# A change to a kernel

A Trainium2 kernel in Tile for eight cores. Each change is traced through the code before it is run; then its result is given, and at the end why.

## The inputs

From the reference program:

~~~python
D_MODEL = 1024
BATCH = 1
SEQ = 1024
DEPTH = 1
MIX_WIDTH = D_MODEL
SB_WIDTH = MIX_WIDTH // 2
SB_HEAD_DIM = 64
SB_HEADS = SB_WIDTH // SB_HEAD_DIM
HG_WIDTH = MIX_WIDTH - SB_WIDTH
HG_HEAD_DIM = 128
HG_HEADS = HG_WIDTH // HG_HEAD_DIM
D_FF = 2816
Q_BLOCK = 128
HG_CHUNK = 64
EPS = 1e-6
IN_WIDTHS = (SB_WIDTH, SB_WIDTH, SB_WIDTH, HG_WIDTH, HG_WIDTH, HG_WIDTH, HG_WIDTH)
IN_COLS = sum(IN_WIDTHS)
IN_SPLITS = tuple(int(s) for s in np.cumsum(IN_WIDTHS)[:-1])
kernel_name = "hybrid_stickbreak_hgrn2_macaron"
_drawn_inputs = setup_float32
def setup_float32(seed: int = 0) -> dict:
    key = jax.random.key(0)
    ks = jax.random.split(key, 20)
    f32 = jnp.float32
    def normal(k, shape, scale):
        return jax.random.normal(k, shape, f32) * scale
    def gain(k, shape):
        return 1.0 + 0.02 * jax.random.normal(k, shape, f32)
    return {
        "x": jax.random.normal(ks[0], (BATCH, SEQ, D_MODEL), f32),
        "ffn1_norm": gain(ks[1], (DEPTH, D_MODEL)),
        "ffn1_w_gate": normal(ks[2], (DEPTH, D_MODEL, D_FF), D_MODEL ** -0.5),
        "ffn1_w_up": normal(ks[3], (DEPTH, D_MODEL, D_FF), D_MODEL ** -0.5),
        "ffn1_w_down": normal(ks[4], (DEPTH, D_FF, D_MODEL), D_FF ** -0.5),
        "mix_norm": gain(ks[5], (DEPTH, D_MODEL)),
        "w_in": normal(ks[6], (DEPTH, D_MODEL, IN_COLS), D_MODEL ** -0.5),
        "sb_out_norm": gain(ks[7], (DEPTH, SB_WIDTH)),
        "hg_lower_bound_logits": normal(ks[8], (DEPTH + 1, HG_WIDTH), 0.1),
        "hg_out_norm": gain(ks[9], (DEPTH, HG_WIDTH)),
        "w_out": normal(ks[10], (DEPTH, MIX_WIDTH, D_MODEL), MIX_WIDTH ** -0.5),
        "ffn2_norm": gain(ks[11], (DEPTH, D_MODEL)),
        "ffn2_w_gate": normal(ks[12], (DEPTH, D_MODEL, D_FF), D_MODEL ** -0.5),
        "ffn2_w_up": normal(ks[13], (DEPTH, D_MODEL, D_FF), D_MODEL ** -0.5),
        "ffn2_w_down": normal(ks[14], (DEPTH, D_FF, D_MODEL), D_FF ** -0.5),
        "final_norm": gain(ks[15], (D_MODEL,)),
    }
def setup_float32(seed=0):
    import zlib
    import numpy as np
    out = dict(_drawn_inputs(seed))
    spreads = {}
    factors = {'ffn1_norm': 5.615,
     'mix_norm': 3.328,
     'sb_out_norm': 5.211,
     'hg_lower_bound_logits': 8.0,
     'hg_out_norm': 8.0,
     'ffn2_norm': 8.0,
     'final_norm': 2.863}
    for name, (base, spread) in spreads.items():
        noise = np.random.default_rng([zlib.crc32(name.encode()), seed]).standard_normal(out[name].shape)
        drawn = base * np.exp(spread * noise) if base else spread * noise
        out[name] = __import__('jax').numpy.asarray(drawn.astype(out[name].dtype))
    for name, factor in factors.items():
        out[name] = (out[name] * factor).astype(out[name].dtype)
    return out
def setup_inputs():
    return {k: jnp.asarray(v).astype(jnp.bfloat16) for k, v in setup_float32(0).items()}
~~~

## The kernel

This version passes the check below. Parts that the changes do not touch are left out, as marked.

~~~python
import contextlib
import numpy as np
from concourse import mybir
import concourse.bass as bass
from concourse.libnrt import get_dma_mask_from_physical, logical_to_physical_core_id
from concourse.replica_groups import CoreAddress, get_cc_xor_peer_info
AF = mybir.ActivationFunctionType
ALU = mybir.AluOpType
AX = mybir.AxisListType
BF = mybir.dt.bfloat16
F32 = mybir.dt.float32
U16 = mybir.dt.uint16
PAIR = ("core_a", "core_b")
GROUP = [list(range(8))]
EPS = 1e-6
# ... lines 16 to 24 left out
def const_tables():
# ... lines 26 to 29 left out
    for L in LEVELS:
        same = (k // (2 * L)) == (q // (2 * L))
        k2, q2 = k % (2 * L) >= L, q % (2 * L) >= L
        masks.append(same & ~k2 & q2)
        tabs.append(same & ((k2 & q2 & (k <= q)) | (~k2 & ~q2 & (k > q))))
    masks.append(k == q)
# ... lines 36 to 38 left out
def kernel(tc, ins, outs):
    nc = tc.nc
    V, S, P, T, SY = nc.vector, nc.scalar, nc.gpsimd, nc.tensor, nc.sync
    out = outs[0]
    pid = nc.partition_id()
    par = pid % 2
# ... lines 45 to 48 left out
    def order(later, earlier):
        tc.add_manual_dep(
            later.ins, earlier.ins.name,
            mybir.DependencyInfo(mybir.DependencyClass.NoSync, mybir.DependencyReason.DATA),
            reason="order",
        )
    with contextlib.ExitStack() as es:
        cst = es.enter_context(tc.sbuf_pool(name="cst", bufs=1))
        wA = es.enter_context(tc.sbuf_pool(name="wA", bufs=17))
        wB = es.enter_context(tc.sbuf_pool(name="wB", bufs=14))
        big = es.enter_context(tc.sbuf_pool(name="big", bufs=1))
        rot = es.enter_context(tc.sbuf_pool(name="rot", bufs=2))
        psA = es.enter_context(tc.psum_pool(name="psA", bufs=2))
        psB = es.enter_context(tc.psum_pool(name="psB", bufs=4))
        dma_hist = []
        def wdma(out_ap, in_ap, depth):
            d = SY.dma_start(out=out_ap, in_=in_ap)
            if len(dma_hist) >= depth:
                tc.add_manual_dep(
                    d.ins, dma_hist[-depth].ins.name,
                    mybir.DependencyInfo(mybir.DependencyClass.Sync, mybir.DependencyReason.DATA),
                    reason="bounded prefetch",
                )
            dma_hist.append(d)
            return d
        def load_A(src, c0, w):
            t = wA.tile([128, 8, 256], BF, name="wa")
# ... lines 76 to 85 stand in the diff
            wdma(t[:, 0:nm, :], src[128 * m0:128 * (m0 + nm), n * 512:(n + 1) * 512].rearrange("(m p) c -> p m c", p=128), 3)
            return t
        def load_down(src, nk):
            return [[(load_B(src, m, min(2, nk - m), n)) for m in range(0, nk, 2)] for n in range(2)]
        xo = big.tile([128, 2, 1024], BF, name="xo", tag="tD")
        xr = ins["x"]
        SY.dma_start(out=xo[:, 0, :], in_=xr[0, 0:128, :])
        SY.dma_start(out=xo[:, 1, :], in_=xr[0, 128:256, :])
        grow = cst.tile([18, 128], BF, name="grow")
        S.dma_start(out=grow[0:8, :], in_=ins["ffn1_norm"][0].rearrange("(k p) -> k p", p=128))
# ... lines 96 to 102 stand in the diff
        P.affine_select(ident[:], onesB[:], pattern=[[1, 128]], compare_op=ALU.is_equal, fill=0.0, base=0, channel_multiplier=-1)
        onesF = cst.tile([128, 128], F32, name="onesF")
        V.memset(onesF[:], 1.0)
        identF = cst.tile([128, 128], F32, name="identF")
        P.affine_select(identF[:], onesF[:], pattern=[[1, 128]], compare_op=ALU.is_equal, fill=0.0, base=0, channel_multiplier=-1)
        mhalf = cst.tile([128, 1], F32, name="mhalf")
        V.memset(mhalf[:], -0.5)
        zero = cst.tile([128, 128], BF, name="zero")
        V.memset(zero[:], 0.0)
        epsc = cst.tile([128, 1], F32, name="epsc")
        V.memset(epsc[:], EPS)
        ident2 = cst.tile([128, 128], BF, name="ident2")
        g1, u1 = [], []
        for n, c0 in enumerate(range(0, 1408, 256)):
            w = min(256, 1408 - c0)
            if n == 0:
                gt, ut = load_A_halves((ins["ffn1_w_gate"][0], ins["ffn1_w_up"][0]), 0)
                g1.append(gt)
                u1.append(ut)
                continue
            g1.append(load_A(ins["ffn1_w_gate"][0], c0, w))
            u1.append(load_A(ins["ffn1_w_up"][0], c0, w))
            if n == 2:
                mark = dma_hist[-1]
        tabs = cst.tile([128, NT, 128], BF, name="tabs")
        masks = cst.tile([128, 9, 128], U16, name="masks")
        gb = cst.tile([128, 3, 1024], BF, name="gb")
        consts = [P.dma_start(out=tabs[:], in_=tabs_d[:]), P.dma_start(out=masks[:], in_=masks_d[:])]
        for n, nm in enumerate(("mix_norm", "ffn2_norm")):
            consts.append(P.dma_start(out=gb[:, n, :], in_=ins[nm][:, :].broadcast_to([128, 1024])))
        consts.append(P.dma_start(out=gb[:, 2, :], in_=ins["final_norm"][None, :].broadcast_to([128, 1024])))
        for c in consts:
            tc.add_manual_dep(c.ins, mark.ins.name, mybir.DependencyInfo(mybir.DependencyClass.Sync, mybir.DependencyReason.DATA), reason="later")
        tri, nones, cmask, sufx, incl, ones = (tabs[:, j, :] for j in range(6))
        lmat = [tabs[:, 6 + j, :] for j in range(7)]
        d1 = load_down(ins["ffn1_w_down"][0], 11)
        win = [None] * 14
        for b_ in (0, 1, 2, 3, 8, 9, 6, 7, 10, 11, 4, 5, 12, 13):
            win[b_] = load_A(ins["w_in"][0], 256 * b_, 256)
        wout = load_down(ins["w_out"][0], 8)
        g2, u2 = [], []
# ... lines 144 to 156 stand in the diff
            dg = rot.tile([128, 128], F32, name="dg")
            V.tensor_scalar(dg[:], identF[:], r, None, ALU.mult)
            rp = psB.tile([128, 128], F32, name="b1")
            T.matmul(rp[:], lhsT=onesF[:], rhs=dg[:], start=True, stop=True)
            V.tensor_copy(dst, rp[:])
        hT = big.tile([128, 8, 256], BF, name="hT", tag="tB")
        xtp = [psA.tile([128, 8, 128], BF, name=f"xtp{s}", tag="a2") for s in range(2)]
        for s in range(2):
            for k in range(8):
                T.transpose(xtp[s][:, k, :], xo[:, s, k * 128:(k + 1) * 128], ident[:])
        for s in range(2):
# ... lines 168 to 184 stand in the diff
        V.tensor_copy(gT[:, 8:18], gp2[:, 8:18])
        dl = cst.tile([128, 3], F32, name="dl")
        V.tensor_tensor(dl[:, 0:1], gT[:, 16:17], gT[:, 17:18], ALU.subtract)
        lbs = cst.tile([128, 2], F32, name="lbs")
        aT = big.tile([128, 11, 256], BF, name="aT", tag="tA")
        last_silu = None
        for m in range(11):
            gt, ut, o = g1[m // 2], u1[m // 2], (m % 2) * 128
            ps = psB.tile([128, 2, 256], F32, name="b1")
            for k in range(8):
                T.matmul(ps[:, 0, :], lhsT=gt[:, k, o:o + 128], rhs=hT[:, k, :], start=k == 0, stop=k == 7)
            for k in range(8):
                T.matmul(ps[:, 1, :], lhsT=ut[:, k, o:o + 128], rhs=hT[:, k, :], start=k == 0, stop=k == 7)
            sg = rot.tile([128, 256], F32, name="sg")
            us = rot.tile([128, 256], F32, name="us")
            V.tensor_tensor(sg[:], ps[:, 0, :], R1f, ALU.mult)
            last_silu = S.activation(sg[:], sg[:], AF.Silu)
            V.tensor_tensor(us[:], ps[:, 1, :], R1f, ALU.mult)
            last_mul = (P if m < 10 else V).tensor_tensor(aT[:, m, :], sg[:], us[:], ALU.mult)
            if m == 9:
# ... lines 205 to 220 stand in the diff
            with tc.collective(replica_groups=GROUP, shared_outs=[yr[n]], sems=1, stream=f"pair{n}") as cc:
                (sem,) = cc.sems
                for arm in tc.SwitchCoreId([mybir.EngineType.Pool]):
# ... lines 224 to 256 stand in the diff
            ps = psB.tile([128, 4, 128], F32, name="b1")
            for t in range(4):
                w, o = win[(c0 + 128 * t) // 256], (128 * t) % 256
                for k in range(8):
                    T.matmul(ps[:, t, :], lhsT=w[:, k, o:o + 128], rhs=h1T[:, k, :], start=k == 0, stop=k == 7)
            return ps
        def proj_N(c0):
            ps = psB.tile([128, 2, 256], F32, name="b1")
            for t in range(2):
                w = win[(c0 + 256 * t) // 256]
                for k in range(8):
                    T.matmul(ps[:, t, :], lhsT=h1T[:, k, :], rhs=w[:, k, :], start=k == 0, stop=k == 7)
            return ps
        s_qk = big.tile([64, 8, 256], BF, name="s_qk", tag="tC")
        for o, c0, sc in ((0, 0, 0.125), (128, 512, 1.0)):
            ps = proj_T(c0)
            for e in range(2):
                V.scalar_tensor_tensor(s_qk[:, e::2, o:o + 128], ps[64 * e:64 * e + 64, :, :], sc, Rm[64 * e:64 * e + 64, :].unsqueeze(1).broadcast_to([64, 4, 128]), ALU.mult, ALU.mult)
        r_qk = big.tile([64, 8, 256], BF, name="r_qk", tag="tB")
        with tc.collective(replica_groups=GROUP, shared_outs=[r_qk[:]], sems=1, stream="qk") as cc:
            (a,) = cc.sems
            i1 = cc.remote_dma_broadcast_einops(r_qk[:], s_qk[:], remote_sem=a, rearrange="R p S f -> S p R f")
            cc.wait_inc(a, i1, acquire=[r_qk[:]])
        early = [S.activation(dl[:, 1:2], dl[:, 0:1], AF.Softplus, scale=-1.0), S.activation(dl[:, 2:3], dl[:, 0:1], AF.Softplus)]
        for e_ in early:
            order(e_, last_silu)
        softplus = list(early)
        s_qf = big.tile([128, 4, 2, 256], BF, name="s_qf", tag="tD")
        fps = proj_T(2048)
        fx = rot.tile([128, 4, 128], F32, name="fx", bufs=1, tag="uq")
        V.tensor_tensor(fx[:], fps[:], Rm[:].unsqueeze(1).broadcast_to([128, 4, 128]), ALU.mult)
        softplus.append(S.activation(s_qf[:, :, 0, 128:256], fx[:], AF.Softplus, scale=-1.0))
        P.tensor_copy(s_qf[:, :, 1, 128:256], s_qf[:, :, 0, 128:256])
        qps = proj_T(1536)
        for e in range(2):
            V.tensor_tensor(s_qf[:, :, e, 0:128], qps[:], Rm[:].unsqueeze(1).broadcast_to([128, 4, 128]), ALU.mult)
        r_qf = big.tile([128, 8, 256], BF, name="r_qf", tag="tE")
        with tc.collective(replica_groups=GROUP, shared_outs=[r_qf[:]], sems=1, stream="qf") as cc:
# ... lines 295 to 315 stand in the diff
        sp = big.tile([128, off[8]], BF, name="sp", tag="tG")
        Rs = [big.tile([128, 768], BF, name="Rs0", tag="tH")]
        rest = big.tile([128, 1920], BF, name="Rs1", tag="tC")
        o = 0
        for j in range(1, 6):
            Rs.append(rest[:, o:o + 128 * (6 - j)])
            o += 128 * (6 - j)
        def pieces(w):
            return [(c, min(w, c + 512)) for c in range(0, w, 512)]
        def zmm(ps, j, lo, hi, start, stop):
            T.matmul(ps[:, lo:hi], lhsT=r_qk[:, j, 128:256], rhs=r_qk[:, j + lo // 128:j + hi // 128, 0:128], start=start, stop=stop)
        for j in range(7, -1, -1):
            w = 1024 - 128 * j
            zp = psA.tile([128, 1024], F32, name="zp", tag="a2")
            for lo, hi in pieces(w):
                zmm(zp, j, lo, hi, True, True)
            softplus.append(S.activation(sp[:, off[j]:off[j + 1]], zp[:, 0:w], AF.Softplus))
            V.tensor_tensor(sp[:, off[j]:off[j] + 128], sp[:, off[j]:off[j] + 128], cmask, ALU.mult)
            if 1 <= j <= 6:
                d = Rs[j - 1]
# ... lines 336 to 341 stand in the diff
        load6 = S.preload_act_table_set("natural_log_exp_and_others")
        for s_ in softplus:
            order(load6, s_)
        def act6(*a, **k):
            i = S.activation(*a, **k)
            order(i, load6)
            return i
        act6(lbs[:, 0:1], dl[:, 1:2], AF.Exp, scale=-1.0)
        act6(lbs[:, 1:2], dl[:, 2:3], AF.Exp, scale=-1.0)
# ... lines 351 to 376 stand in the diff
        pidf = cst.tile([128, 2], F32, name="pidf")
        V.memset(pidf[:, 0:1], 0.0)
        V.memset(pidf[:, 1:2], 1.0)
        V.tensor_copy(pf[:], pidf[:, bass.ds(par, 1)])
        def exp_sums(terms):
            ap = psB.tile([128, 4, 128], F32, name="b1")
            for c in range(4):
                for n, (l, mt) in enumerate(terms[c]):
                    T.matmul(ap[:, c, :], lhsT=l, rhs=mt, start=n == 0, stop=n == len(terms[c]) - 1)
            e = rot.tile([128, 512], BF, name="e", bufs=2)
            act6(e[:], ap[:].rearrange("p a b -> p (a b)"), AF.Exp)
            return e
        def halves(t, L):
            v = t.rearrange("p (n two l) -> p n two l", two=2, l=L)
            return v[:, :, 0, :], v[:, :, 1, :]
        def mul_halves(e, L):
            (o0, o1) = halves(e, L)
            (P if 4 <= L <= 64 else V).tensor_tensor(o0, o0, halves(kk[:], L)[0], ALU.mult)
            V.tensor_tensor(o1, o1, halves(q[:], L)[1], ALU.mult)
        def level(L):
            if L == 128:
                terms = [[(lo_[:, c, :], sufx if c % 2 == 0 else incl)] for c in range(4)]
            else:
                terms = [
                    [(lo_[:, 0, :], sufx), (lo_[:, 1, :], ones)],
                    [(lo_[:, 1, :], sufx)],
                    [(lo_[:, 2, :], incl)],
                    [(lo_[:, 3, :], incl), (lo_[:, 2, :], ones)],
# ... lines 405 to 415 left out
        def hg_exps(c):
            ap = psA.tile([128, 1024], F32, name="ap", tag="a2")
            T.matmul(ap[:, 0:512], lhsT=lo_[:, c, :], rhs=tabs[:, 6:10, :], start=True, stop=True)
            T.matmul(ap[:, 512:896], lhsT=lo_[:, c, :], rhs=tabs[:, 10:13, :], start=True, stop=True)
            act6(E[:, :, c, :], ap[:, 0:896].rearrange("p (a b) -> p a b", b=128), AF.Exp)
        kn = rot.tile([128, 4, 128], BF, name="kn", bufs=1)
        def hg_state():
            e = exp_sums([[(lff[:, c, :], sufx)] + [(lff[:, d, :], ones) for d in range(c + 1, 4)] for c in range(4)])
            V.tensor_tensor(e[:], e[:], kf[:], ALU.mult)
            ktp = psB.tile([128, 4, 128], BF, name="b1")
            for c in range(4):
                T.transpose(ktp[:, c, :], e[:, c * 128:(c + 1) * 128], ident[:])
            V.tensor_copy(kn[:], ktp[:])
        def hg_state2():
            sps = psB.tile([128, 128], F32, name="b1")
            for c in range(4):
                T.matmul(sps[:], lhsT=kn[:, c, :], rhs=r_i[:, c, :], start=c == 0, stop=c == 3)
            V.tensor_scalar(St[:], sps[:], pf[:], None, ALU.mult)
        def hg_qst():
            e = exp_sums([[(lo_[:, c, :], incl)] + [(lo_[:, d, :], ones) for d in range(c)] for c in range(4)])
            V.tensor_tensor(qst[:], e[:], q[:], ALU.mult)
        def hg_mul(li):
            mul_halves(E[:, li, :, :].rearrange("p a b -> p (a b)"), LEVELS[li])
        def hg_small(li):
            dps = psB.tile([128, 4, 128], F32, name="b1")
            for c in range(4):
                cs = slice(c * 128, (c + 1) * 128)
                lt, rt = (E[:, li, c, :], E[:, li, c, :]) if li < 7 else (kk[:, cs], q[:, cs])
                T.matmul(dps[:, c, :], lhsT=lt, rhs=rt, start=True, stop=True)
            V.copy_predicated(scd[:], masks[:, li + 1, :].unsqueeze(1).broadcast_to([128, 4, 128]), dps[:])
        def hg_256():
            qk = level(256)
            p_ = psB.tile([128, 2, 256], F32, name="b1")
            for c in range(2):
                T.matmul(p_[:, c, :], lhsT=qk[:, c * 128:(c + 1) * 128], rhs=qk[:, 256:512], start=True, stop=True)
            V.tensor_copy(s256[:], p_[:])
        def hg_128():
            qk = level(128)
            p_ = psB.tile([128, 2, 128], F32, name="b1")
            for c in range(2):
                T.matmul(p_[:, c, :], lhsT=qk[:, c * 256:c * 256 + 128], rhs=qk[:, c * 256 + 128:c * 256 + 256], start=True, stop=True)
            V.tensor_copy(s128[:], p_[:])
        ops = psB.tile([128, 8, 64], F32, name="b1")
        def attn_step(j):
            w = 1024 - 128 * j
            cp = psA.tile([128, 1024], F32, name="cp", tag="a2")
            for lo, hi in pieces(w):
                zmm(cp, j, lo, hi, True, False)
                T.matmul(cp[:, lo:hi], lhsT=tri, rhs=sp[:, off[j] + lo:off[j] + hi], start=False, stop=hi <= 128)
                r0 = max(lo, 256)
                if r0 < hi:
                    T.matmul(cp[:, r0:hi], lhsT=nones, rhs=Rs[j][:, r0 - 256:hi - 256], start=False, stop=lo > 0)
                if lo == 0 and hi > 128:
                    T.matmul(cp[:, 128:256], lhsT=nones, rhs=sp[:, off[j + 1]:off[j + 1] + 128], start=False, stop=True)
            wt = rot.tile([128, 1024], BF, name="wt", tag="rb")
            act6(wt[:, 0:w], cp[:, 0:w], AF.Exp)
            V.copy_predicated(wt[:, 0:128], masks[:, 0, :], zero[:])
            for i in range(j, 8):
                T.matmul(ops[:, i, :], lhsT=wt[:, (i - j) * 128:(i - j + 1) * 128], rhs=r_v[:, j, :], start=(j == 7), stop=(j == 0), skip_group_check=True)
        steps = {
            7: [lambda: hg_exps(0), lambda: hg_exps(1)],
            6: [lambda: hg_exps(2), lambda: hg_exps(3), hg_state],
            5: [lambda: hg_mul(0), hg_qst, lambda: hg_small(0)],
            4: [lambda: hg_mul(1), hg_256, lambda: hg_mul(2), lambda: hg_small(1)],
            3: [lambda: hg_mul(3), lambda: hg_small(2), hg_state2],
            2: [hg_128, lambda: hg_mul(4), lambda: hg_small(3)],
            1: [lambda: hg_mul(5), lambda: hg_small(4), lambda: hg_mul(6), lambda: hg_small(5)],
            0: [lambda: hg_small(6), lambda: hg_small(7)],
        }
        for j in range(7, -1, -1):
# ... lines 486 to 503 stand in the diff
            (a,) = cc.sems
            i1 = cc.remote_dma_broadcast_einops(r_o[:], s_o[:], remote_sem=a, rearrange="R p S f -> S p R f")
            cc.wait_inc(a, i1, acquire=[r_o[:]])
        s_h = big.tile([128, 8, 128], BF, name="s_h")
        zh = P.memset(s_h[:], 0.0)
        order(zh, last_pool)
        hps = psB.tile([128, 4, 128], F32, name="b1")
        mm = [(t, qst[:, t * 128:(t + 1) * 128], St[:]) for t in range(4)]
        mm += [(t, s128[:, t // 2, :], vo[:, t - 1, :]) for t in (1, 3)]
        mm += [(t, s256[:, c, (t - 2) * 128:(t - 1) * 128], vo[:, c, :]) for t in (2, 3) for c in range(2)]
        mm += [(t, scd[:, t, :], vo[:, t, :]) for t in range(4)]
# ... lines 515 to 521 stand in the diff
            (bb,) = cc.sems
# ... lines 523 to 533 stand in the diff
        for k in range(4):
            T.transpose(mtp[:, k, :], rof[:, k * 128:(k + 1) * 128], ident[:])
# ... lines 536 to 542 stand in the diff
        for k in range(4):
            ks = slice(k * 128, (k + 1) * 128)
            if k % 2 == 0:
                V.tensor_tensor(mh[:, k:k + 2, :], r_h[:, 2 * k:2 * k + 4:2, :], r_h[:, 2 * k + 1:2 * k + 4:2, :], ALU.add)
                V.tensor_tensor(mhb[:, k * 128:k * 128 + 256], mh[:, k:k + 2, :].rearrange("p a b -> p (a b)"), gs[:, k * 128:k * 128 + 256], ALU.mult)
            T.transpose(mtp[:, k, :], mhb[:, ks], ident[:])
            if k % 2 == 1:
# ... lines 550 to 564 stand in the diff
            ps = psB.tile([128, 2, 2, 128], F32, name="b1")
            for w, t in ((0, gt), (1, ut)):
                for e in range(2):
                    for k in range(8):
                        T.matmul(ps[:, w, e, :], lhsT=t[:, k, e * 128:(e + 1) * 128], rhs=h2T[:, k, :], start=k == 0, stop=k == 7)
            sg = rot.tile([128, 256], F32, name="sg")
            sg3 = sg[:].rearrange("p (a b) -> p a b", b=128)
# ... lines 572 to 599 stand in the diff
                phys = [logical_to_physical_core_id(base + r_, arm.node_id_4) for r_ in range(8)]
# ... lines 601 to 610 stand in the diff
                (SY if c % 2 else S).dma_start(out=out[0, c * 128:(c + 1) * 128, :], in_=fin[c - 1][:])
~~~

## The check

Each version is built for the chip and then run in the instruction-level simulator with its race detector on. The run must end, and the outputs must be finite and agree with the reference within bounds. A version can fail by a data race, a semaphore race, a deadlock, NaN or inf, wrong values, a read of memory that it has not written, or a refusal by the build. The simulator fills memory that was never written with NaN and refuses most reads of bytes that still belong to an earlier tile. Tile gives a tile its slot at its first write; tiles of one tag take their slots in the order in which the code first writes them, while other ready work may be reordered; a deadlock over slots is found when the kernel is built.

## Change 1, to the kernel above

~~~diff
--- before.py
+++ after.py
@@ -76,10 +76,12 @@
             wdma(t[:, :, 0:w], src[:, c0:c0 + w].rearrange("(k p) n -> p k n", p=128), 2)
             return t
         def load_A_halves(srcs, c0):
-            ts = [wA.tile([128, 8, 256], BF, name="wa") for _ in srcs]
-            for h in range(2):
-                for t, src in zip(ts, srcs):
-                    wdma(t[:, :, h * 128:h * 128 + 128], src[:, c0 + h * 128:c0 + h * 128 + 128].rearrange("(k p) n -> p k n", p=128), 3)
+            ts = []
+            for src in srcs:
+                t = wA.tile([128, 8, 256], BF, name="wa")
+                for h in range(2):
+                    wdma(t[:, 4 * h:4 * h + 4, :], src[512 * h:512 * h + 512, c0:c0 + 256].rearrange("(k p) n -> p k n", p=128), 3)
+                ts.append(t)
             return ts
         def load_B(src, m0, nm, n):
             t = wB.tile([128, 2, 512], BF, name="wb")
@@ -96,7 +98,7 @@
         S.dma_start(out=grow[8:12, :], in_=ins["sb_out_norm"][0].rearrange("(k p) -> k p", p=128))
         S.dma_start(out=grow[12:16, :], in_=ins["hg_out_norm"][0].rearrange("(k p) -> k p", p=128))
         S.dma_start(out=grow[16:18, :], in_=ins["hg_lower_bound_logits"][:, :])
-        S.preload_act_table_set("silu_and_others")
+        silu0 = S.preload_act_table_set("silu_and_others")
         onesB = cst.tile([128, 128], BF, name="onesB")
         V.memset(onesB[:], 1.0)
         ident = cst.tile([128, 128], BF, name="ident")
@@ -144,13 +146,27 @@
         for c0 in range(0, 2816, 256):
             g2.append(load_A(ins["ffn2_w_gate"][0], c0, 256))
             u2.append(load_A(ins["ffn2_w_up"][0], c0, 256))
-        d2 = load_down(ins["ffn2_w_down"][0], 22)
+        d2 = []
+        for m in range(0, 22, 2):
+            t = load_B(ins["ffn2_w_down"][0], m, 2, 0)
+            d2 += [t[:, 0, :], t[:, 1, :]]
+        d2w = []
+        for m in range(0, 22, 4):
+            nm = min(4, 22 - m)
+            t = wA.tile([128, 8, 256], BF, name="wa")
+            tv = t[:].rearrange("p (a b) c -> p a (b c)", b=2)
+            wdma(tv[:, 0:nm, :], ins["ffn2_w_down"][0][128 * m:128 * (m + nm), 512:1024].rearrange("(m p) c -> p m c", p=128), 2)
+            d2w += [tv[:, e, :] for e in range(nm)]
         gps = psB.tile([128, 18], BF, name="b1")
         T.transpose(gps[:, 0:8], grow[0:8, :], ident[0:8, 0:8])
         gT = cst.tile([128, 18], F32, name="gT")
         V.tensor_copy(gT[:, 0:8], gps[:, 0:8])
-        def rsqrt_col(ss, add, name):
-            V.tensor_scalar(ss[:, 2:3], ss[:, 0:1], add, None, ALU.add)
+        def rsqrt_col(ss, add):
+            i = V.tensor_scalar(ss[:, 2:3], ss[:, 0:1], add, None, ALU.add)
+            P.tensor_tensor(ss[:, 3:4], ss[:, 2:3], mhalf[:], ALU.pow)
+            return i
+        def rsqrt_sum(ss, add):
+            V.scalar_tensor_tensor(ss[:, 2:3], ss[:, 0:1], add, ss[:, 1:2], ALU.add, ALU.add)
             P.tensor_tensor(ss[:, 3:4], ss[:, 2:3], mhalf[:], ALU.pow)
             return ss[:, 3:4]
         def row_bcast(r, dst):
@@ -168,17 +184,16 @@
             for lo, hi in ((0, 2), (2, 5)):
                 V.tensor_tensor(hT[:, lo:hi, s * 128:(s + 1) * 128], xtp[s][:, lo:hi, :], gT[:, lo:hi].unsqueeze(2).broadcast_to([128, hi - lo, 128]), ALU.mult)
             for k in range(5, 8):
-                S.mul(hT[:, k, s * 128:(s + 1) * 128], xtp[s][:, k, :], gT[:, k:k + 1])
-        V.tensor_scalar(ident2[:], ident[:], 2.0, None, ALU.mult)
+                hm = S.mul(hT[:, k, s * 128:(s + 1) * 128], xtp[s][:, k, :], gT[:, k:k + 1])
+                order(hm, silu0)
+        hv = V.tensor_scalar(ident2[:], ident[:], 2.0, None, ALU.mult)
         R1 = cst.tile([128, 2, 128], F32, name="R1")
         for s in range(2):
             junk = rot.tile([128, 1024], BF, name="junk", tag="ra", bufs=1)
-            ss = rot.tile([128, 4], F32, name="ss", bufs=4)
-            S.activation(junk[:], xo[:, s, :], AF.Square, accum_out=ss[:, 0:1])
-            r = rsqrt_col(ss, 1024 * EPS, "x")
-            r32 = cst.tile([128, 1], F32, name=f"r1_{s}")
-            V.tensor_scalar(r32[:], r, 32.0, None, ALU.mult)
-            row_bcast(r32[:], R1[:, s, :])
+            ss = cst.tile([128, 4], F32, name=f"ss1_{s}")
+            order(S.activation(junk[:], xo[:, s, :], AF.Square, scale=1.0 / 32, accum_out=ss[:, 0:1]), hm)
+            order(rsqrt_col(ss, EPS), hv)
+            row_bcast(ss[:, 3:4], R1[:, s, :])
         R1f = R1[:].rearrange("p a b -> p (a b)")
         gp2 = psB.tile([128, 18], BF, name="b1")
         T.transpose(gp2[:], grow[:], ident[0:18, 0:18])
@@ -205,16 +220,16 @@
                 last_pool = last_mul
         def down(ps, act, sl, w, nk, n, first, last):
             for m in range(nk):
-                i = T.matmul(ps[:, n, :], lhsT=act[:, m, sl], rhs=w[n][m // 2][:, m % 2, :], start=first and m == 0, stop=last and m == nk - 1)
+                i = T.matmul(ps[n][:], lhsT=act[:, m, sl], rhs=w[n][m // 2][:, m % 2, :], start=first and m == 0, stop=last and m == nk - 1)
             return i
         own = bass.ds(par * 128, 128)
         other = bass.ds(128 - par * 128, 128)
-        pp = psA.tile([128, 2, 512], F32, name="pp", tag="a2")
+        pp = [psB.tile([128, 512], F32, name="b1") for _ in range(2)]
         yps = big.tile([128, 2, 512], BF, name="yp", tag="tF")
         yp = [yps[:, n, :] for n in range(2)]
         for n in range(2):
             down(pp, aT, other, d1, 11, n, True, True)
-            (V.tensor_copy if n == 0 else S.copy)(yp[n], pp[:, n, :])
+            (V.tensor_copy if n == 0 else S.copy)(yp[n], pp[n][:])
         yrs = big.tile([128, 2, 512], BF, name="yr", tag="tH")
         yr = [yrs[:, n, :] for n in range(2)]
         for n in range(2):
@@ -224,33 +239,33 @@
                     peer = get_cc_xor_peer_info(arm.logical, 1, node_id_4=arm.node_id_4)
                     cc.remote_dma(yr[n], yp[n], remote_sem=sem, pid=peer.peer_pid, routing_id=peer.peer_routing_id, dma_engine_mask=peer.peer_dma_mask)
                 cc.wait_inc(sem, 16, acquire=[yr[n]])
-        po = psA.tile([128, 2, 512], F32, name="po", tag="a2")
+        po = [psA.tile([128, 512], F32, name=f"po{n}", tag="a2") for n in range(2)]
         for n in range(2):
-            T.matmul(po[:, n, :], lhsT=ident2[:], rhs=xo[:, bass.ds(par, 1), n * 512:(n + 1) * 512].rearrange("p a b -> p (a b)"), start=True, stop=False)
+            T.matmul(po[n][:], lhsT=ident2[:], rhs=xo[:, bass.ds(par, 1), n * 512:(n + 1) * 512].rearrange("p a b -> p (a b)"), start=True, stop=False)
             down(po, aT, own, d1, 11, n, False, False)
-            T.matmul(po[:, n, :], lhsT=ident[:], rhs=yr[n], start=False, stop=True)
-        def from_psum(ps, gain, dstT, scale, keep, eps_add, last_act):
+            T.matmul(po[n][:], lhsT=ident[:], rhs=yr[n], start=False, stop=True)
+        def from_psum(ps, gain, dstT, scale, keep, eps_add, after):
             xg = rot.tile([128, 1024], BF, name="xg", tag="rb")
             tp = psB.tile([128, 8, 128], BF, name="b1")
             junk = rot.tile([128, 1024], BF, name="junk", tag="ra", bufs=1)
             ss = rot.tile([128, 4], F32, name="ss", bufs=4)
             for n in range(2):
-                V.tensor_tensor(xg[:, n * 512:(n + 1) * 512], ps[:, n, :], gain[:, n * 512:(n + 1) * 512], ALU.mult)
-                S.activation(junk[:, n * 512:(n + 1) * 512], ps[:, n, :], AF.Square, accum_out=ss[:, n:n + 1])
+                V.tensor_tensor(xg[:, n * 512:(n + 1) * 512], ps[n][:], gain[:, n * 512:(n + 1) * 512], ALU.mult)
+                sq_ = S.activation(junk[:, n * 512:(n + 1) * 512], ps[n][:], AF.Square, scale=1.0 / 32, accum_out=ss[:, n:n + 1])
+                if after is not None:
+                    order(sq_, after)
                 for k in range(4 * n, 4 * n + 4):
                     T.transpose(tp[:, k, :], xg[:, k * 128:(k + 1) * 128], ident[:])
                 V.tensor_copy(dstT[:, 4 * n:4 * n + 4, :], tp[:, 4 * n:4 * n + 4, :])
-            V.tensor_tensor(ss[:, 0:1], ss[:, 0:1], ss[:, 1:2], ALU.add)
-            r = rsqrt_col(ss, eps_add, "n")
+            r = rsqrt_sum(ss, eps_add)
             for n in range(2):
-                S.mul(keep[:, n * 512:(n + 1) * 512], ps[:, n, :], scale)
+                S.mul(keep[:, n * 512:(n + 1) * 512], ps[n][:], scale)
             return r
         x1 = big.tile([128, 1024], F32, name="x1")
         h1T = big.tile([128, 8, 128], BF, name="h1T", tag="tI")
-        r = from_psum(po, gb[:, 0, :], h1T, 0.5, x1, 4096 * EPS, None)
+        r = from_psum(po, gb[:, 0, :], h1T, 0.5, x1, 4 * EPS, None)
         rm = cst.tile([128, 2], F32, name="rm")
-        V.tensor_scalar(rm[:, 0:1], r, 32.0, None, ALU.mult)
-        V.tensor_scalar(rm[:, 1:2], r, -32.0, None, ALU.mult)
+        V.tensor_copy(rm[:, 0:1], r)
         Rm = cst.tile([128, 128], F32, name="Rm")
         row_bcast(rm[:, 0:1], Rm[:])
         def proj_T(c0):
@@ -295,21 +310,6 @@
             (a,) = cc.sems
             i1 = cc.remote_dma_broadcast_einops(r_qf[:], s_qf[:].rearrange("p a b c -> p (a b) c"), remote_sem=a, rearrange="R p S f -> S p R f")
             cc.wait_inc(a, i1, acquire=[r_qf[:]])
-        s_i = big.tile([128, 4, 2, 128], BF, name="s_i", tag="tJ")
-        ps = proj_N(2560)
-        V.tensor_scalar(s_i[:, :, 0, :], ps[:].rearrange("p a (b c) -> p (a b) c", c=128), rm[:, 0:1], None, ALU.mult)
-        P.tensor_copy(s_i[:, :, 1, :], s_i[:, :, 0, :])
-        s_v = big.tile([128, 8, 64], BF, name="s_v")
-        vps = proj_N(1024)
-        V.tensor_scalar(s_v[:].rearrange("p a b -> p (a b)"), vps[:].rearrange("p a b -> p (a b)"), rm[:, 0:1], None, ALU.mult)
-        r_i = big.tile([128, 8, 128], BF, name="r_i", tag="tK")
-        r_v = big.tile([128, 8, 64], BF, name="r_v")
-        with tc.collective(replica_groups=GROUP, shared_outs=[r_i[:], r_v[:]], sems=2, stream="iv") as cc:
-            a, b = cc.sems
-            i1 = cc.remote_dma_broadcast_einops(r_i[:], s_i[:].rearrange("p a b c -> p (a b) c"), remote_sem=a, rearrange="R p S f -> S p R f")
-            i2 = cc.remote_dma_broadcast_einops(r_v[:], s_v[:], remote_sem=b, rearrange="R p S f -> S p R f")
-            cc.wait_inc(a, i1, acquire=[r_i[:]])
-            cc.wait_inc(b, i2, acquire=[r_v[:]])
         off = [0]
         for j in range(8):
             off.append(off[-1] + 1024 - 128 * j)
@@ -336,6 +336,24 @@
                 V.tensor_tensor(d[:, 0:128], sp[:, off[j] + 128:off[j] + 256], sp[:, off[j + 1]:off[j + 1] + 128], ALU.add)
                 if j < 6:
                     V.tensor_tensor(d[:, 128:128 * (7 - j)], sp[:, off[j] + 256:off[j + 1]], Rs[j][:, 0:128 * (6 - j)], ALU.add)
+        s_i = big.tile([128, 4, 2, 128], BF, name="s_i", tag="tJ")
+        ps = proj_N(2560)
+        V.tensor_scalar(s_i[:, :, 0, :], ps[:].rearrange("p a (b c) -> p (a b) c", c=128), rm[:, 0:1], None, ALU.mult)
+        P.tensor_copy(s_i[:, :, 1, :], s_i[:, :, 0, :])
+        s_v = big.tile([128, 8, 64], BF, name="s_v")
+        vps = proj_N(1024)
+        V.tensor_scalar(s_v[:].rearrange("p a b -> p (a b)"), vps[:].rearrange("p a b -> p (a b)"), rm[:, 0:1], None, ALU.mult)
+        r_i = big.tile([128, 8, 128], BF, name="r_i", tag="tK")
+        r_v = big.tile([128, 8, 64], BF, name="r_v")
+        with tc.collective(replica_groups=GROUP, shared_outs=[r_i[:], r_v[:]], sems=2, stream="iv") as cc:
+            a, b = cc.sems
+            i1 = cc.remote_dma_broadcast_einops(r_i[:], s_i[:].rearrange("p a b c -> p (a b) c"), remote_sem=a, rearrange="R p S f -> S p R f")
+            i2 = cc.remote_dma_broadcast_einops(r_v[:], s_v[:], remote_sem=b, rearrange="R p S f -> S p R f")
+            cc.wait_inc(a, i1, acquire=[r_i[:]])
+            cc.wait_inc(b, i2, acquire=[r_v[:]])
+        gps2 = proj_N(3072)
+        gs = big.tile([128, 512], F32, name="gs")
+        V.tensor_scalar(gs[:], gps2[:].rearrange("p a b -> p (a b)"), rm[:, 0:1], None, ALU.mult)
         own_q = r_qf[:, bass.ds(par * 4, 4), 0:128]
         uq = rot.tile([128, 4, 128], F32, name="uq", bufs=1, tag="uq")
         softplus.append(S.activation(uq[:], own_q, AF.Softplus, scale=-1.0))
@@ -351,26 +369,25 @@
         lb, olb = lbs[:, 0:1], lbs[:, 1:2]
         nol = cst.tile([128, 1], F32, name="nol")
         V.tensor_scalar(nol[:], olb, -1.0, None, ALU.mult)
-        uf = big.tile([128, 8, 128], F32, name="uf", tag="tF")
-        act6(uf[:], r_qf[:, :, 128:256], AF.Exp, scale=-1.0)
-        uff = uf[:].rearrange("p a b -> p (a b)")
-        lf = big.tile([128, 1024], BF, name="lf", tag="tL")
-        act6(lf[:], uff, AF.Ln, bias=lb, scale=olb)
-        ltp = psB.tile([128, 8, 128], BF, name="b1")
-        for c in range(8):
-            T.transpose(ltp[:, c, :], lf[:, c * 128:(c + 1) * 128], ident[:])
+        uf = big.tile([128, 2, 512], F32, name="uf", tag="tF")
+        lf = big.tile([128, 2, 512], BF, name="lf", tag="tL")
         lo_ = big.tile([128, 4, 128], BF, name="lo_")
         lff = big.tile([128, 4, 128], BF, name="lff")
-        V.tensor_copy(lo_[:], ltp[:, bass.ds(par * 4, 4), :])
-        V.tensor_copy(lff[:], ltp[:, 0:4, :])
-        act6(uq[:], uq[:], AF.Exp, scale=-1.0)
-        q = big.tile([128, 512], BF, name="q")
-        q3 = q[:].rearrange("p (a b) -> p a b", b=128)
-        V.tensor_tensor(q3, uq[:], own_q, ALU.mult)
         kk = big.tile([128, 512], BF, name="kk")
         kf = big.tile([128, 512], BF, name="kf")
-        V.tensor_scalar(kk[:].rearrange("p (a b) -> p a b", b=128), uf[:, bass.ds(par * 4, 4), :], nol[:], olb, ALU.mult, ALU.add)
-        V.tensor_scalar(kf[:], uff[:, 0:512], nol[:], olb, ALU.mult, ALU.add)
+        q = big.tile([128, 512], BF, name="q")
+        for h, (l_, k_) in enumerate(((lo_, kk), (lff, kf))):
+            src = r_qf[:, bass.ds(par * 4, 4), 128:256] if h == 0 else r_qf[:, 0:4, 128:256]
+            act6(uf[:, h, :].rearrange("p (a b) -> p a b", b=128), src, AF.Exp, scale=-1.0)
+            act6(lf[:, h, :], uf[:, h, :], AF.Ln, bias=lb, scale=olb)
+            ltp = psB.tile([128, 4, 128], BF, name="b1")
+            for c in range(4):
+                T.transpose(ltp[:, c, :], lf[:, h, c * 128:(c + 1) * 128], ident[:])
+            V.tensor_copy(l_[:], ltp[:])
+            V.tensor_scalar(k_[:], uf[:, h, :], nol[:], olb, ALU.mult, ALU.add)
+            if h == 0:
+                act6(uq[:], uq[:], AF.Exp, scale=-1.0)
+                V.tensor_tensor(q[:].rearrange("p (a b) -> p a b", b=128), uq[:], own_q, ALU.mult)
         vo = big.tile([128, 4, 128], BF, name="vo")
         P.tensor_copy(vo[:], r_i[:, bass.ds(par * 4, 4), :])
         pf = cst.tile([128, 1], F32, name="pf")
@@ -486,18 +503,24 @@
             attn_step(j)
             for f_ in steps[j]:
                 f_()
-        gps2 = proj_N(3072)
-        gs = big.tile([128, 512], F32, name="gs")
-        V.tensor_scalar(gs[:], gps2[:].rearrange("p a b -> p (a b)"), rm[:, 0:1], None, ALU.mult)
-        def head_scale(ps, nh, d, dst_scale):
+        def head_scale(ps, nh, d, dst, split):
             sq = rot.tile([128, 512], F32, name="sq", bufs=1, tag="uq")
-            S.activation(sq[:], ps[:].rearrange("p a b -> p (a b)"), AF.Square)
-            V.reduce_sum(dst_scale, sq[:].rearrange("p (a b) -> p a b", b=d), axis=AX.X)
-            act6(dst_scale, dst_scale, AF.Ln, scale=1.0 / d, bias=epsc[:])
-            act6(dst_scale, dst_scale, AF.Exp, scale=-0.5)
+            psf = ps[:].rearrange("p a b -> p (a b)")
+            if split:
+                for c in range(nh):
+                    cs = slice(c * d, (c + 1) * d)
+                    if c < nh // 2:
+                        S.activation(sq[:, cs], psf[:, cs], AF.Square, accum_out=dst[:, c:c + 1])
+                    else:
+                        V.scalar_tensor_tensor(sq[:, cs], psf[:, cs], 1.0, psf[:, cs], ALU.mult, ALU.mult, accum_out=dst[:, c:c + 1])
+            else:
+                S.activation(sq[:], psf, AF.Square)
+                V.reduce_sum(dst, sq[:].rearrange("p (a b) -> p a b", b=d), axis=AX.X)
+            act6(dst, dst, AF.Ln, scale=1.0 / d, bias=epsc[:])
+            return act6(dst, dst, AF.Exp, scale=-0.5)
         s_o = big.tile([128, 8, 64], BF, name="s_o")
         osc = cst.tile([128, 8], F32, name="osc")
-        head_scale(ops, 8, 64, osc[:])
+        head_scale(ops, 8, 64, osc[:], False)
         V.tensor_tensor(s_o[:], ops[:], osc[:].unsqueeze(2).broadcast_to([128, 8, 64]), ALU.mult)
         r_o = big.tile([128, 8, 64], BF, name="r_o")
         with tc.collective(replica_groups=GROUP, shared_outs=[r_o[:]], sems=1, stream="bo") as cc:
@@ -515,7 +538,7 @@
         for n, (t, l, rr) in enumerate(mm):
             last_hps = T.matmul(hps[:, t, :], lhsT=l, rhs=rr, start=n == 0, stop=n >= len(mm) - 4, skip_group_check=True)
         hsc = cst.tile([128, 4], F32, name="hsc")
-        head_scale(hps, 4, 128, hsc[:])
+        last6 = head_scale(hps, 4, 128, hsc[:], True)
         V.tensor_tensor(s_h[:, bass.ds(par * 4, 4), :], hps[:], hsc[:].unsqueeze(2).broadcast_to([128, 4, 128]), ALU.mult)
         r_h = big.tile([128, 8, 128], BF, name="r_h")
         with tc.collective(replica_groups=GROUP, shared_outs=[r_h[:]], sems=1, stream="bh") as cc:
@@ -523,11 +546,12 @@
             i2 = cc.remote_dma_broadcast_einops(r_h[:], s_h[:], remote_sem=bb, rearrange="R p S f -> S p R f")
             cc.wait_inc(bb, i2, acquire=[r_h[:]])
         pre_silu = S.preload_act_table_set("silu_and_others")
+        order(pre_silu, last6)
         gate = S.activation(gs[:], gs[:], AF.Silu)
         order(gate, pre_silu)
-        wo = psA.tile([128, 2, 512], F32, name="wo", tag="a2")
+        wo = [psA.tile([128, 512], F32, name=f"wo{n}", tag="a2") for n in range(2)]
         for n in range(2):
-            order(T.matmul(wo[:, n, :], lhsT=identF[:], rhs=x1[:, n * 512:(n + 1) * 512], start=True, stop=False), last_hps)
+            order(T.matmul(wo[n][:], lhsT=identF[:], rhs=x1[:, n * 512:(n + 1) * 512], start=True, stop=False), last_hps)
         mT = big.tile([128, 8, 128], BF, name="mT")
         rof = r_o[:].rearrange("p a b -> p (a b)")
         mtp = psB.tile([128, 4, 128], BF, name="b1")
@@ -536,7 +560,7 @@
         V.tensor_tensor(mT[:, 0:4, :], mtp[:], gT[:, 8:12].unsqueeze(2).broadcast_to([128, 4, 128]), ALU.mult)
         for n in range(2):
             for m in range(4):
-                T.matmul(wo[:, n, :], lhsT=mT[:, m, :], rhs=wout[n][m // 2][:, m % 2, :], start=False, stop=False)
+                T.matmul(wo[n][:], lhsT=mT[:, m, :], rhs=wout[n][m // 2][:, m % 2, :], start=False, stop=False)
         mh = big.tile([128, 4, 128], BF, name="mh", tag="lff")
         mhb = big.tile([128, 512], BF, name="mhb", tag="kf")
         mtp = psB.tile([128, 4, 128], BF, name="b1")
@@ -550,15 +574,14 @@
                 V.tensor_tensor(mT[:, 3 + k:5 + k, :], mtp[:, k - 1:k + 1, :], gT[:, 11 + k:13 + k].unsqueeze(2).broadcast_to([128, 2, 128]), ALU.mult)
         for n in range(2):
             for m in range(4, 8):
-                T.matmul(wo[:, n, :], lhsT=mT[:, m, :], rhs=wout[n][m // 2][:, m % 2, :], start=False, stop=m == 7)
+                T.matmul(wo[n][:], lhsT=mT[:, m, :], rhs=wout[n][m // 2][:, m % 2, :], start=False, stop=m == 7)
         x2 = big.tile([128, 1024], F32, name="x2", tag="tC")
         h2T = big.tile([128, 8, 128], BF, name="h2T", tag="tI")
-        r = from_psum(wo, gb[:, 1, :], h2T, 1.0, x2, 1024 * EPS, pre_silu)
+        r = from_psum(wo, gb[:, 1, :], h2T, 1.0, x2, EPS, gate)
         r2 = cst.tile([128, 2], F32, name="r2")
-        V.tensor_scalar(r2[:, 0:1], r, 32.0, None, ALU.mult)
-        V.tensor_scalar(r2[:, 1:2], r, 16.0, None, ALU.mult)
+        V.tensor_scalar(r2[:, 1:2], r, 0.5, None, ALU.mult)
         R2 = cst.tile([128, 128], F32, name="R2")
-        row_bcast(r2[:, 0:1], R2[:])
+        row_bcast(r, R2[:])
         bT = big.tile([128, 22, 128], BF, name="bT", tag="tA")
         for m2 in range(11):
             gt, ut = g2[m2], u2[m2]
@@ -572,28 +595,32 @@
             V.tensor_tensor(sg3, ps[:, 0, :, :], R2[:].unsqueeze(1).broadcast_to([128, 2, 128]), ALU.mult)
             S.activation(sg[:], sg[:], AF.Silu)
             V.tensor_tensor(bT[:, 2 * m2:2 * m2 + 2, :], sg3, ps[:, 1, :, :], ALU.mult)
-        yo = psA.tile([128, 2, 512], F32, name="yo", tag="a2")
         x3 = big.tile([128, 1024], F32, name="x3", tag="tD")
+        xg3 = big.tile([128, 512], F32, name="xg3", tag="tB")
         junk = rot.tile([128, 1024], BF, name="junk", tag="ra", bufs=1)
-        ss = rot.tile([128, 4], F32, name="ss", bufs=4)
-        for n in range(2):
-            down(yo, bT, slice(0, 128), d2, 22, n, True, True)
-            sl = slice(n * 512, (n + 1) * 512)
-            V.scalar_tensor_tensor(x3[:, sl], yo[:, n, :], r2[:, 1:2], x2[:, sl], ALU.mult, ALU.add)
-            S.activation(junk[:, sl], x3[:, sl], AF.Square, accum_out=ss[:, n:n + 1])
-        V.tensor_tensor(ss[:, 0:1], ss[:, 0:1], ss[:, 1:2], ALU.add)
-        r = rsqrt_col(ss, 1024 * EPS, "fin")
-        xg3 = big.tile([128, 1024], F32, name="xg3", tag="tB")
-        P.tensor_tensor(xg3[:, 0:512], x3[:, 0:512], gb[:, 2, 0:512], ALU.mult)
+        ss = cst.tile([128, 4], F32, name="ss3")
+        sp3 = cst.tile([128, 4], F32, name="sp3")
+        for n, (lo, hi) in enumerate(((0, 512), (512, 896), (896, 1024))):
+            yo = psA.tile([128, 512], F32, name="yo", tag="a2")
+            for m in range(22):
+                rhs = d2[m] if n == 0 else d2w[m][:, lo - 512:hi - 512]
+                T.matmul(yo[:, 0:hi - lo], lhsT=bT[:, m, :], rhs=rhs, start=m == 0, stop=m == 21)
+            V.scalar_tensor_tensor(x3[:, lo:hi], yo[:, 0:hi - lo], r2[:, 1:2], x2[:, lo:hi], ALU.mult, ALU.add)
+            S.activation(junk[:, lo:hi], x3[:, lo:hi], AF.Square, scale=1.0 / 32, accum_out=sp3[:, n:n + 1])
+            if n == 0:
+                P.tensor_tensor(xg3[:], x3[:, 0:512], gb[:, 2, 0:512], ALU.mult)
+            if n == 1:
+                V.tensor_tensor(ss[:, 0:1], sp3[:, 0:1], sp3[:, 1:2], ALU.add)
+        V.scalar_tensor_tensor(ss[:, 2:3], ss[:, 0:1], EPS, sp3[:, 2:3], ALU.add, ALU.add)
+        P.tensor_tensor(ss[:, 3:4], ss[:, 2:3], mhalf[:], ALU.pow)
+        r = ss[:, 3:4]
         fo = big.tile([128, 1024], BF, name="fo", tag="tJ")
-        r32 = cst.tile([128, 1], F32, name="r32")
-        V.tensor_scalar(r32[:], r, 32.0, None, ALU.mult)
-        S.mul(fo[:, 0:512], xg3[:, 0:512], r32[:])
-        V.scalar_tensor_tensor(fo[:, 512:1024], x3[:, 512:1024], r32[:], gb[:, 2, 512:1024], ALU.mult, ALU.mult)
+        S.mul(fo[:, 0:512], xg3[:], r)
+        V.scalar_tensor_tensor(fo[:, 512:1024], x3[:, 512:1024], r, gb[:, 2, 512:1024], ALU.mult, ALU.mult)
         fin = [big.tile([128, 1024], BF, name=f"fin{i_}", tag=t_) for i_, t_ in enumerate(("tI", "tK", "tL", "r_h", "mT", "gs", "s_h"))]
         fall = [f_[:] for f_ in fin]
-        with tc.collective(replica_groups=GROUP, shared_outs=fall, sems=1, stream="gather") as cc:
-            (a,) = cc.sems
+        with tc.collective(replica_groups=GROUP, shared_outs=fall, sems=7, stream="gather") as cc:
+            gsem = list(cc.sems)
             for arm in tc.SwitchCoreId([mybir.EngineType.Pool]):
                 rank = arm.logical % 8
                 base = arm.logical - rank
@@ -601,10 +628,11 @@
                 masks_ = [get_dma_mask_from_physical(p_, phys[0]) for p_ in phys]
                 if rank == 0:
                     cc.wait_entry_barrier(synchronizes=[])
-                    cc.wait_inc(a, sum(bin(m_).count("1") for m_ in masks_[1:]), acquire=fall)
+                    for c in range(1, 8):
+                        cc.wait_inc(gsem[c - 1], bin(masks_[c]).count("1"), acquire=[fall[c - 1]])
                 else:
                     dst = CoreAddress.from_physical(phys[0])
-                    cc.remote_dma(fin[rank - 1][:], fo[:], remote_sem=a, pid=dst.pnc, routing_id=dst.rid, dma_engine_mask=masks_[rank])
+                    cc.remote_dma(fin[rank - 1][:], fo[:], remote_sem=gsem[rank - 1], pid=dst.pnc, routing_id=dst.rid, dma_engine_mask=masks_[rank])
         with tc.If(pid == 0):
             SY.dma_start(out=out[0, 0:128, :], in_=fo[:])
             for c in range(1, 8):
~~~

### Trace

1. Hunks in order.
 - `load_A_halves`: tag `wa`; each tile is now filled by row halves.
 - `silu0` names the first table load.
 - `d2` keeps only columns 0:512 in `wB`. `d2w` puts columns 512:1024 into six `wa` tiles. `rsqrt_col` changes, and `rsqrt_sum` is new.
 - First norm: `scale=1.0 / 32`, `ss1_{s}` in `cst`, two order edges.
 - `pp` becomes two `b1` banks; `po` becomes two `a2` slots; `from_psum` takes a list.
 - The `iv` exchange and `gps2`/`gs` move to after the `sp` loop and before `load6`.
 - `uf`/`lf` are computed in two halves.
 - `head_scale` gains `split`, with ScalarE and VectorE squares.
 - `pre_silu` gets an edge; `wo` becomes two `a2` slots; the `r2` constants change.
 - The final down projection runs in three column pieces with `sp3`, `ss3` and a half-width `xg3`.
 - The gather uses seven semaphores.

2. `load_A_halves`. For h=0, `t[:, 0:4, :]` takes rows 0:512; for h=1, `t[:, 4:8, :]` takes rows 512:1024. Each is rearranged to [128, 4, 256], so all 8 k-blocks are written before `gt[:, k, o:o + 128]` reads them.

3. Can the `wa` slots deadlock? First-write order is g1/u1 0-11, win 12-25, g2/u2 26-47, d2w 48-53, in 17 slots.
 - Tile 42 needs tile 25, the last `win` tile, which `gps2` frees.
 - Tile 47 needs tile 30 (`g2[2]`), freed by `m2 = 2`.
 - Tile 53 needs tile 36 (`g2[5]`), freed by `m2 = 5`.
 - In `wB`, d1 is 0-11, wout 12-19, d2 20-30, in 14 slots. Tile 30 needs the slot of a `wout` tile, freed by the last `wo` matmuls.
 
 On the sync queue the d2 loads follow g2/u2 and precede d2w. Each wait is for work whose weights come earlier in that queue, so there is no cycle.

4. `d2w` shapes. [128, 8, 256] viewed with b=2 is [128, 4, 512]. The trips m=0, 4, ..., 16 give four views each and m=20 gives `nm` = 2: 22 views. `d2` also has 22. The rhs slices are 0:384 and 384:512, inside 512.

5. PSUM space. The `a2` slot stays at 4 KiB (two banks) times 2; `b1` is one bank times 4: eight banks. `pp` is 512 fp32, exactly one bank each. `wo0` and `wo1` take both `a2` slots; does `yo` then starve? `yo` number 0 needs `wo0` released after readers such as `S.mul(keep...)`, which needs `wo` and the `tC` slot of `x2`, free after the attention matmuls. `yo` number 2 needs `yo` number 0 released by its `scalar_tensor_tensor`. Both waits end.

6. Norm arithmetic. Square of x/32 summed over 1024 is the mean. In the first norm, adding EPS and raising to -0.5 gives what the old code got by `1024 * EPS` and 32. `po` holds twice x1, so 4 times EPS is right, and `rm[:, 0:1]` takes r directly. For `wo`, EPS and `r2[:, 1:2]` = 0.5r replace 16 times the unscaled root. `rm[:, 1:2]` and `r2[:, 0:1]` are no longer written; no printed line reads them. At the end, `ss[:, 2:3]` is (sp3[0]+sp3[1]+EPS)+sp3[2], with all three columns written by the loop.

7. Order edges. `hm` after `silu0`, the first squares after `hm`, `rsqrt_col` after `hv`: each earlier instruction depends only on x, the gains and transposes, never on R1. `pre_silu` waits on `last6`, `gate` on `pre_silu`, and the second-norm squares on `gate`; `wo` needs `r_h`, itself after `last6`. No loop arises.

8. Moved block. `proj_N` reads `h1T` (tag `tI`), whose successor `h2T` is written much later; `rm[:, 0:1]` is written earlier. `r_i`, `r_v` and `gs` are still written before `vo`, `attn_step(7)` and `gate`. The receiving waits `cc.wait_inc(a, i1, ...)` and `cc.wait_inc(b, i2, ...)` moved with the block.

9. Halves of `uf`. h=0 uses chunks `par * 4` to `par * 4 + 3` for `lo_` and `kk`; h=1 uses chunks 0-3 for `lff` and `kf`. That is the same data as the old `ltp` and `uf` slices. `uq` is exponentiated before the `q` product. Lines 405 to 415 are left out, so a use of `q3` or `uff` there cannot be seen.

10. `head_scale(hps, 4, 128, hsc[:], True)`. `psf` is a view of `hps`, a `b1` PSUM tile. Trips c=0 and 1 use ScalarE with one PSUM input and accumulate into `hsc[:, 0:1]` and `hsc[:, 1:2]`. Trips c=2 and 3 run `V.scalar_tensor_tensor(sq[:, cs], psf[:, cs], 1.0, psf[:, cs], ALU.mult, ALU.mult, accum_out=dst[:, c:c + 1])`. Are both tensor inputs legal? in0 and in1 are both `psf[:, cs]`, both in PSUM; the scalar is an immediate. The Trainium skill's PSUM page says a VectorE instruction may take at most one tensor input from PSUM, and that a second one is read as zeros with no error reported. No SBUF copy stands between.

11. Consequence. For c=2 and 3 the product is psf times 0, so `hsc[:, 2:4]` is 0. Then Ln of 0 + EPS is about -13.8, and Exp with scale -0.5 gives 1000. `s_h` for half the tokens' blocks is 1000 times the raw head output, where about 1/rms was wanted. EPS keeps it finite. It goes through `r_h`, `mh`, `wo` and into the residual: finite and far off. The old code squared `psf` on ScalarE with a single PSUM operand.

12. Do ScalarE and VectorE collide on the `hps` bank? They share a bank, and Tile serializes any same-bank pair of engines within a tensor. Their `sq` slices (0:256 and 256:512) and `dst` columns are disjoint.

13. Final loop. `x3` is written at 0:512, 512:896 and 896:1024. `xg3` reads the first piece after it is written, on GpSimd from SBUF only. `V.scalar_tensor_tensor(x3..., yo..., r2..., x2...)` has one PSUM tensor input, which is legal. `fo` covers all 1024 columns.

14. Gather. Rank r increments `gsem[r - 1]` once per engine in `masks_[r]`; rank 0 waits for `bin(masks_[c]).count("1")` on `gsem[c - 1]`. Each semaphore has one sender and one waiter, so no mixed increments can meet a wait.

15. Weighing. Slots, semaphores and arithmetic close. The remaining fault is the pair of PSUM tensor inputs in step 10, met on every schedule and every core. By the rule as stated nothing reports it, so a refusal ranks below wrong values. The doubt is whether the simulator follows the chip here. The forecast is finite wrong values from head blocks 2 and 3.

Verdict before the run: it gives wrong values (chance of passing: 37 in 100).

### Result

The version was refused by the build.

~~~text
AssertionError: scalar_tensor_tensor: in0 and in1 cannot both be in PSUM; an instruction reads at most one non-scalar input from PSUM (copy one to SBUF first)
~~~

## Trying a fix

Step 10 already names the line: with `split` True, `V.scalar_tensor_tensor` takes `psf[:, cs]` as in0 and in1, both views of the `b1` tile `hps`, as in the message. Only its forecast of silent zeros was wrong, because the build refuses. VectorE needs an SBUF copy for one input.

~~~diff
--- before.py
+++ after.py
@@ -508,10 +508,11 @@
             psf = ps[:].rearrange("p a b -> p (a b)")
             if split:
-                for c in range(nh):
+                for c in range(nh // 2):
                     cs = slice(c * d, (c + 1) * d)
-                    if c < nh // 2:
-                        S.activation(sq[:, cs], psf[:, cs], AF.Square, accum_out=dst[:, c:c + 1])
-                    else:
-                        V.scalar_tensor_tensor(sq[:, cs], psf[:, cs], 1.0, psf[:, cs], ALU.mult, ALU.mult, accum_out=dst[:, c:c + 1])
+                    S.activation(sq[:, cs], psf[:, cs], AF.Square, accum_out=dst[:, c:c + 1])
+                hs = slice((nh // 2) * d, nh * d)
+                V.tensor_copy(sq[:, hs], psf[:, hs])
+                V.tensor_tensor(sq[:, hs], psf[:, hs], sq[:, hs], ALU.mult)
+                V.reduce_sum(dst[:, nh // 2:nh], sq[:, hs].rearrange("p (a b) -> p a b", b=d), axis=AX.X)
             else:
                 S.activation(sq[:], psf, AF.Square)
~~~

VectorE now copies columns 256:512 of `hps` into `sq`, squares them with one PSUM and one SBUF input, and sums two groups of 128 into `hsc[:, 2:4]`. ScalarE still fills `hsc[:, 0:2]`. No tile or slot is added, and the in-place product covers identical elements. The other printed VectorE lines have at most one PSUM tensor input. The remaining risk is a fault elsewhere in this large change, which the build refusal hid; passing is still likelier. Chance of passing: 72 in 100.

The patched version passed the check.

The pass confirms that the build accepts the split once one VectorE input comes from SBUF, and that the outputs agree with the reference; the patched version was not run on a chip. The patch cures the fault. ScalarE and VectorE still take two blocks each. It gives up the fused product and sum with `accum_out` for a copy, a product and a `V.reduce_sum`. No other printed line needs mending.

## Why change 1 failed

The deciding rule is that one instruction reads at most one non-scalar input from PSUM. The refusal prints it, and the Trainium skill's PSUM page gives the same limit for VectorE tensor inputs. Before the change, `S.activation` squared all of `hps` as its single tensor input, and `V.reduce_sum` read only the SBUF tile `sq`.

On a chip. The build refuses this version, so no program exists and nothing reaches a chip.

The trace in hindsight. Step 10 found the right line and the right rule. Steps 11 and 15 went wrong in choosing how it fails: "By the rule as stated nothing reports it, so a refusal ranks below wrong values." The skill page's words that no error is reported concern the chip. The trace carried them over to the builder, though no printed line showed the builder accepting two PSUM operands.

What should have weighed in before the run is that the limit is static. Both operands come from one `psB` tile, so their memory is known when the instruction is built, and the check described counts "a refusal by the build" among the ways to fail. A builder that tests such a limit stops the version before any value exists, so a refusal should not have ranked below wrong values.

The arithmetic of step 11 (Ln near -13.8, scale 1000) therefore describes values that no run produced. The trace named no second fault, and the pass of the patched version shows none in the check.

Step 3 has a slip that does not bear on the result: `wB` tile 16 is `wout[1][0]`, which holds m = 0 and 1, so the first group of `wout` matmuls (`for m in range(4)`) frees it, not the last. The last group frees tile 15, `wout[0][3]`; the waits still end.

To carry over. When a change gives a VectorE instruction two tensor inputs, trace each of them to its pool: two non-scalar inputs in PSUM break the one-input limit, and the builder refuses such a `scalar_tensor_tensor`, even though the skill page says the chip reports no error.
